# A change to a kernel

A Trainium2 kernel in Tile. Each change is traced through the code before it is run; then its result is given, and at the end why.

## The inputs

From the reference program:

~~~python
D_MODEL = 1024
BATCH = 1
SEQ = 256
DEPTH = 2
D_CONV = D_MODEL
CONV_WIDTH = 3
RET_HEADS = 4
RET_QK_DIM = 128
RET_V_DIM = 256
RET_QK = RET_HEADS * RET_QK_DIM
RET_V = RET_HEADS * RET_V_DIM
CHUNK = 128
ROPE_BASE = 10000.0
D_FF = 4 * D_MODEL
EPS = 1e-6
MAX_START = 1024
IN_SIZES = (D_CONV, D_CONV, D_CONV, RET_QK, RET_QK, RET_V, RET_V, D_MODEL, D_MODEL)
D_IN = 3 * D_CONV + 2 * RET_QK + 2 * RET_V + 2 * D_MODEL
kernel_name = "hybrid_conv_retention_gated_block"
_drawn_inputs = setup_inputs
def setup_inputs(seed: int = 0) -> dict:
    key = jax.random.key(seed)
    ks = jax.random.split(key, 14)
    f32 = jnp.float32
    def dense(k, fan_in, fan_out):
        return jax.random.normal(k, (DEPTH, fan_in, fan_out), f32) * (fan_in ** -0.5)
    def gain(k, shape):
        return 1.0 + 0.02 * jax.random.normal(k, shape, f32)
    x = jax.random.normal(ks[0], (BATCH, SEQ, D_MODEL), f32)
    start = jax.random.randint(ks[1], (BATCH, 1), 0, MAX_START, dtype=jnp.int32)
    positions = (start + jnp.arange(SEQ, dtype=jnp.int32)[None, :]).astype(jnp.int32)
    return {
        "x": x,
        "positions": positions,
        "norm_mix": gain(ks[2], (DEPTH, D_MODEL)),
        "w_in": dense(ks[3], D_MODEL, D_IN),
        "conv_w": jax.random.normal(ks[4], (DEPTH, CONV_WIDTH, D_CONV), f32) * (CONV_WIDTH ** -0.5),
        "w_conv_out": dense(ks[5], D_CONV, D_MODEL),
        "ret_norm": gain(ks[6], (DEPTH, RET_V)),
        "w_ret_out": dense(ks[7], RET_V, D_MODEL),
        "w_o": dense(ks[8], D_MODEL, D_MODEL),
        "norm_mlp": gain(ks[9], (DEPTH, D_MODEL)),
        "w_up": dense(ks[10], D_MODEL, D_FF),
        "w_down": dense(ks[11], D_FF, D_MODEL),
        "norm_final": gain(ks[12], (D_MODEL,)),
    }
def setup_inputs(seed=0):
    import zlib
    import numpy as np
    out = dict(_drawn_inputs(seed))
    spreads = {}
    factors = {'ret_norm': 6.841, 'norm_final': 8.36, 'norm_mlp': 3.237}
    for name, (base, spread) in spreads.items():
        noise = np.random.default_rng([zlib.crc32(name.encode()), seed]).standard_normal(out[name].shape)
        drawn = base * np.exp(spread * noise) if base else spread * noise
        out[name] = __import__('jax').numpy.asarray(drawn.astype(out[name].dtype))
    for name, factor in factors.items():
        out[name] = (out[name] * factor).astype(out[name].dtype)
    return out
~~~

## The kernel

This version passes the check below.

~~~python
import math
from contextlib import ExitStack
import numpy as np
import concourse.bass as bass
import concourse.tile as tile
from concourse import mybir
from concourse._compat import with_exitstack
from concourse.masks import make_identity
F32 = mybir.dt.float32
F32R = mybir.dt.float32r
BF16 = mybir.dt.bfloat16
I32 = mybir.dt.int32
AF = mybir.ActivationFunctionType
ALU = mybir.AluOpType
P = 128
D = 1024
T = 256
KT = D // P
DEPTH = 2
HEADS = 4
DFF = 4096
EPS = 1e-6
NPAIR = 4
BLK = KT * 2 * P
FIRST = (1, 1, 2, 4)
WARM = 8
Q0, K0, V0, G0, GA0, GB0 = 3072, 3584, 4096, 5120, 6144, 7168
IN_ORDER = (
    [("q", Q0), ("q", Q0 + 256), ("k", K0), ("k", K0 + 256)]
    + [("v", V0 + 256 * i) for i in range(4)]
    + [("g", G0 + 256 * i) for i in range(4)]
    + [(n, o + 256 * i) for i in range(4) for n, o in (("cc", 1024), ("cu", 2048), ("cb", 0))]
    + [("ga", GA0 + 256 * i) for i in range(4)]
    + [("gb", GB0 + 256 * i) for i in range(4)]
)
BLOCKS_PER_LAYER = 32 + 4 * 3 + 16 + 16
G_MIX, G_MLP, G_RET, W_CONV, PER_LAYER = 0, 8, 16, 24, 48
@with_exitstack
def trunk_kernel(ctx, tc, xT, pos, w, par, cst, mask, out):
    nc = tc.nc
    PS = bass.MemoryType.PSUM
    const = ctx.enter_context(tc.tile_pool(name="const", bufs=1))
    raw_p = ctx.enter_context(tc.tile_pool(name="raw", bufs=3))
    hi_p = ctx.enter_context(tc.tile_pool(name="whi", bufs=3))
    lo_p = ctx.enter_context(tc.tile_pool(name="wlo", bufs=3))
    s8 = ctx.enter_context(tc.tile_pool(name="s8", bufs=11))
    tmp = ctx.enter_context(tc.tile_pool(name="tmp", bufs=8))
    small = ctx.enter_context(tc.tile_pool(name="small", bufs=4))
    sums = ctx.enter_context(tc.tile_pool(name="sums", bufs=1))
    bc = ctx.enter_context(tc.tile_pool(name="bc", bufs=1))
    ps_main = ctx.enter_context(tc.tile_pool(name="ps_main", bufs=5, space=PS))
    ps_misc = ctx.enter_context(tc.tile_pool(name="ps_misc", bufs=3, space=PS))
    n_par = par.shape[1]
    x = const.tile([P, KT, T], F32, name="x")
    ident = const.tile([P, P], F32, name="ident")
    ones = const.tile([P, P], F32, name="ones")
    idle = const.tile([P, 2 * T], BF16, name="idle")
    par_sb = const.tile([P, n_par], F32, name="par_sb")
    cst_sb = const.tile([P, 2], F32, name="cst_sb")
    mask_sb = const.tile([P, HEADS, T], F32, name="mask_sb")
    cos_t = const.tile([P, T], F32, name="cos_t")
    sin_t = const.tile([P, T], F32, name="sin_t")
    def stile(name, dt=F32):
        return s8.tile([P, KT, T], dt, tag="s8", name=name)
    def t2(name, dt=F32):
        return tmp.tile([P, 2, T], dt, tag="tmp", name=name)
    def split_block(raw, hi, lo, s):
        nc.scalar.copy(hi[:, s], raw[:, s])
        nc.vector.tensor_tensor(out=lo[:, s], in0=raw[:, s], in1=hi[:, s].bitcast(F32), op=ALU.subtract)
    def block_tiles():
        raw = raw_p.tile([P, BLK], F32, tag="raw", name="raw")
        whi = hi_p.tile([P, BLK], F32R, tag="whi", name="whi")
        wlo = lo_p.tile([P, BLK], F32R, tag="wlo", name="wlo")
        return raw, whi, wlo
    def load_block(i):
        raw, whi, wlo = block_tiles()
        nc.sync.dma_start(out=raw, in_=w[i])
        for p in range(2):
            split_block(raw, whi, wlo, slice(p * BLK // 2, (p + 1) * BLK // 2))
        return whi, wlo
    cnt = [0]
    ready = []
    def next_block(width=2 * P):
        i = cnt[0]
        cnt[0] += 1
        parts = ready.pop() if ready else load_block(i)
        return tuple(t.rearrange("p (k n) -> p k n", n=width) for t in parts)
    waiting = []
    def later(n, fn, *args):
        waiting.append([cnt[0] + n, fn, args])
    def run_waiting(everything=False):
        while True:
            due = [e for e in waiting if everything or e[0] <= cnt[0]]
            if not due:
                return
            waiting.remove(due[0])
            due[0][1](*due[0][2])
    def three(o, a, b, s, e, skip=True):
        (ah, al), (bh, bl) = a, b
        nc.tensor.matmul(o, lhsT=ah, rhs=bh, start=s, stop=False, skip_group_check=skip)
        nc.tensor.matmul(o, lhsT=ah, rhs=bl, start=False, stop=False, skip_group_check=skip)
        nc.tensor.matmul(o, lhsT=al, rhs=bh, start=False, stop=e, skip_group_check=skip)
    def proj(act, n_blocks=1):
        ps = ps_main.tile([P, 2, T], F32, tag="mm", name="ps")
        for b in range(n_blocks):
            whi, wlo = next_block()
            ahi, alo = act[b]
            for k in range(KT):
                for j in range(2):
                    c = slice(j * P, (j + 1) * P)
                    three(
                        ps[:, j, :], (whi[:, k, c], wlo[:, k, c]), (ahi[:, k, :], alo[:, k, :]),
                        b == 0 and k == 0 and j == 0, b == n_blocks - 1 and k == KT - 1,
                    )
            run_waiting()
        return ps
    def proj_one(act, n_blocks=2):
        ps = ps_main.tile([P, T], F32, tag="mm", name="ps1")
        n = 2 * KT
        for b in range(n_blocks):
            whi, wlo = next_block(P)
            for k in range(n):
                ahi, alo = act[(b * n + k) // KT]
                three(
                    ps, (whi[:, k, :], wlo[:, k, :]), (ahi[:, k % KT, :], alo[:, k % KT, :]),
                    b == 0 and k == 0, b == n_blocks - 1 and k == n - 1,
                )
            run_waiting()
        return ps
    def proj_tokens(act):
        ps = ps_main.tile([P, 2, T], F32, tag="mm", name="ps")
        whi, wlo = next_block()
        ahi, alo = act
        for k in range(KT):
            for j in range(2):
                c = slice(j * P, (j + 1) * P)
                (o, s, e) = (ps[:, j, :], k == 0 and j == 0, k == KT - 1)
                nc.tensor.matmul(o, lhsT=ahi[:, k, c], rhs=whi[:, k, :], start=s, stop=False, skip_group_check=True)
                nc.tensor.matmul(o, lhsT=ahi[:, k, c], rhs=wlo[:, k, :], start=False, stop=False, skip_group_check=True)
                nc.tensor.matmul(o, lhsT=alo[:, k, c], rhs=whi[:, k, :], start=False, stop=e, skip_group_check=True)
        run_waiting()
        return ps
    def split(src, hi, lo):
        nc.scalar.copy(hi, src)
        nc.vector.tensor_tensor(out=lo, in0=src, in1=hi.bitcast(F32), op=ALU.subtract)
    def rsqrt(y, v, scale, alloc):
        m, a = alloc("rs_m"), alloc("rs_a")
        yi = y.bitcast(I32)
        nc.vector.tensor_scalar(out=m, in0=v, scalar1=scale, scalar2=EPS, op0=ALU.mult, op1=ALU.add)
        nc.vector.tensor_scalar(
            out=yi, in0=m.bitcast(I32), scalar1=-0.5, scalar2=float(0x5F3759DF), op0=ALU.mult, op1=ALU.add
        )
        for _ in range(3):
            nc.vector.tensor_tensor(out=a, in0=y, in1=y, op=ALU.mult)
            nc.vector.scalar_tensor_tensor(out=a, in0=a, scalar=-0.5, in1=m, op0=ALU.mult, op1=ALU.mult)
            nc.vector.scalar_tensor_tensor(out=y, in0=a, scalar=1.5, in1=y, op0=ALU.add, op1=ALU.mult)
    def column_sums(o, src):
        nc.tensor.matmul(o, lhsT=ones, rhs=src, start=True, stop=True)
    class Norm:
        def __init__(self, gain, name):
            self.gain, self.name = gain, name
            self.sum = sums.tile([P, 2, T], F32, tag="sum", name=f"{name}_sum")
            if gain is not None:
                self.hi = stile(f"{name}_hi", F32R)
                self.lo = stile(f"{name}_lo", F32R)
        def split(self, k):
            g = self.gain[:, k:k + 1]
            nc.scalar.activation(self.hi[:, k, :], x[:, k, :], AF.Copy, scale=g)
            nc.vector.scalar_tensor_tensor(
                out=self.lo[:, k, :], in0=x[:, k, :], scalar=g, in1=self.hi[:, k, :].bitcast(F32),
                op0=ALU.mult, op1=ALU.subtract,
            )
        def square(self, p):
            s = slice(2 * p, 2 * p + 2)
            if p == 0:
                nc.scalar.activation(self.sum, x[:, s, :], AF.Square)
            else:
                sq = t2("sq")
                nc.scalar.activation(sq, x[:, s, :], AF.Square)
                nc.gpsimd.tensor_tensor(out=self.sum, in0=self.sum, in1=sq, op=ALU.add)
        def pair(self, p):
            for k in (2 * p, 2 * p + 1):
                self.split(k)
            self.square(p)
        def total(self):
            nc.gpsimd.tensor_tensor(
                out=self.sum[:, 0, :], in0=self.sum[:, 0, :], in1=self.sum[:, 1, :], op=ALU.add
            )
            st = ps_misc.tile([P, T], F32, tag="misc", name=f"{self.name}_st")
            column_sums(st, self.sum[:, 0, :])
            return st
    def gains(layer, at, n=KT):
        o = layer * PER_LAYER + at
        return par_sb[:, o:o + n]
    def both(t):
        return t.unsqueeze(1).broadcast_to([t.shape[0], 2, T])
    nc.vector.memset(idle, 0.0)
    nc.scalar.dma_start(out=par_sb, in_=par)
    norm = Norm(gains(0, G_MIX), "mix0")
    first = block_tiles()
    k0 = 0
    for n in FIRST:
        s = slice(k0 * 2 * P, (k0 + n) * 2 * P)
        nc.sync.dma_start(out=x[:, k0:k0 + n, :], in_=xT[:, k0:k0 + n, :])
        nc.sync.dma_start(out=first[0][:, s], in_=w[0, :, s])
        k0 += n
    for k in range(KT):
        norm.split(k)
        split_block(*first, slice(k * 2 * P, (k + 1) * 2 * P))
    ready.append(first[1:])
    warm = ps_misc.tile([P, 2 * T], F32, tag="misc", name="warm")
    for _ in range(WARM):
        nc.tensor.matmul(warm, lhsT=idle[:, :P], rhs=idle, start=True, stop=True)
    nc.gpsimd.dma_start(out=cst_sb, in_=cst)
    pos_i = const.tile([P, T], I32, name="pos_i")
    nc.gpsimd.dma_start(out=pos_i, in_=pos.broadcast_to([P, T]))
    nc.gpsimd.dma_start(out=mask_sb, in_=mask)
    make_identity(nc, ident)
    nc.gpsimd.memset(ones, 1.0)
    def rotation_tables():
        ang, n_, r, u, v = (tmp.tile([P, T], F32, tag="tmp", name=nm) for nm in ("ang", "turns", "red", "sh", "ch"))
        nc.vector.tensor_copy(ang, pos_i)
        nc.vector.tensor_scalar(out=ang, in0=ang, scalar1=cst_sb[:, 0:1], scalar2=None, op0=ALU.mult)
        big = 12582912.0
        nc.vector.tensor_scalar(
            out=n_, in0=ang, scalar1=1.0 / (2 * math.pi), scalar2=big, op0=ALU.mult, op1=ALU.add
        )
        nc.vector.tensor_scalar(out=n_, in0=n_, scalar1=big, scalar2=None, op0=ALU.subtract)
        c1, c2 = 6.0, 0.28125
        c3 = float(np.float32(round((2 * math.pi - c1 - c2) * 2.0 ** 17) / 2.0 ** 17))
        c4 = float(np.float32(2 * math.pi - c1 - c2 - c3))
        src = ang
        for c in (c1, c2, c3, c4):
            nc.vector.scalar_tensor_tensor(out=r, in0=n_, scalar=-c, in1=src, op0=ALU.mult, op1=ALU.add)
            src = r
        nc.scalar.activation(u, r, AF.Sin, scale=0.5)
        nc.vector.tensor_scalar(out=r, in0=r, scalar1=-1.0, scalar2=None, op0=ALU.mult)
        nc.vector.scalar_tensor_tensor(out=n_, in0=r, scalar=-1.0, in1=r, op0=ALU.mult, op1=ALU.max)
        nc.vector.tensor_scalar(
            out=n_, in0=n_, scalar1=-0.5, scalar2=math.pi / 2, op0=ALU.mult, op1=ALU.add
        )
        nc.scalar.activation(v, n_, AF.Sin)
        nc.vector.tensor_tensor(out=sin_t, in0=u, in1=v, op=ALU.mult)
        nc.vector.tensor_scalar(
            out=sin_t, in0=sin_t, scalar1=cst_sb[:, 1:2], scalar2=None, op0=ALU.mult
        )
        nc.vector.tensor_tensor(out=cos_t, in0=u, in1=u, op=ALU.mult)
        nc.vector.tensor_scalar(out=cos_t, in0=cos_t, scalar1=-2.0, scalar2=1.0, op0=ALU.mult, op1=ALU.add)
    for layer in range(DEPTH):
        act = [(norm.hi, norm.lo)]
        rr, rr2, cosq, sinq, cosk, sink = (
            bc.tile([P, T], F32, tag=n, name=n) for n in ("rr", "rr2", "cosq", "sinq", "cosk", "sink")
        )
        def factors(norm=norm):
            rsqrt(rr, norm.total(), 1.0 / D, lambda n: tmp.tile([P, T], F32, tag="tmp", name=n))
            nc.vector.tensor_tensor(out=rr2, in0=rr, in1=rr, op=ALU.mult)
            nc.vector.tensor_tensor(out=cosq, in0=cos_t, in1=rr, op=ALU.mult)
            nc.vector.tensor_tensor(out=sinq, in0=sin_t, in1=rr, op=ALU.mult)
            nc.gpsimd.tensor_tensor(out=cosk, in0=cos_t, in1=rr2, op=ALU.mult)
            nc.gpsimd.tensor_tensor(out=sink, in0=sin_t, in1=rr2, op=ALU.mult)
        if layer == 0:
            def begin():
                for p in range(NPAIR):
                    norm.square(p)
                rotation_tables()
                factors()
            later(1, begin)
        else:
            later(1, factors)
        qk = stile("qk")
        vt = s8.tile([P, 2, HEADS, T], F32, tag="s8", name="vt")
        sg = stile("sg")
        ta = tb = None
        yc_hi, yc_lo = stile("yc_hi", F32R), stile("yc_lo", F32R)
        yr_hi = yr_lo = None
        sc = None
        seen = {}
        def rotate(p, ps, cosr, sinr):
            d = qk[:, 2 * p:2 * p + 2, :]
            nc.vector.tensor_tensor(out=d, in0=ps, in1=both(cosr), op=ALU.mult)
            w_ = t2("rot")
            nc.vector.tensor_tensor(out=w_[0:64], in0=ps[64:128], in1=both(sinr[64:128, :]), op=ALU.mult)
            nc.vector.tensor_tensor(out=w_[64:128], in0=ps[0:64], in1=both(sinr[0:64, :]), op=ALU.mult)
            nc.gpsimd.tensor_tensor(out=d, in0=d, in1=w_, op=ALU.add)
        def value(h, ps):
            mu = small.tile([P, 2], F32, tag="mu", name="mu")
            nc.vector.tensor_reduce(out=mu, in_=ps, axis=mybir.AxisListType.X, op=ALU.add)
            nc.vector.tensor_scalar(out=mu, in0=mu, scalar1=1.0 / T, scalar2=None, op0=ALU.mult)
            for c in range(2):
                nc.vector.tensor_scalar(
                    out=vt[:, c, h, :], in0=ps[:, c, :], scalar1=mu[:, c:c + 1], scalar2=None, op0=ALU.subtract
                )
        def gate(p, ps):
            gr, th = t2("gr"), t2("th")
            nc.vector.tensor_tensor(out=gr, in0=ps, in1=both(rr), op=ALU.mult)
            nc.scalar.activation(th, gr, AF.Tanh, scale=0.5)
            nc.vector.scalar_tensor_tensor(
                out=sg[:, 2 * p:2 * p + 2, :], in0=th, scalar=1.0, in1=gr, op0=ALU.add, op1=ALU.mult
            )
        def merge_gate(dst, p, ps):
            d = dst[:, 2 * p:2 * p + 2, :]
            nc.vector.tensor_tensor(out=d, in0=ps, in1=both(rr), op=ALU.mult)
            nc.scalar.activation(d, d, AF.Tanh, scale=0.5)
        def conv_in(p, ps_u, z):
            nc.vector.tensor_tensor(out=z, in0=ps_u, in1=z, op=ALU.mult)
            acc = t2("acc")
            for j in range(2):
                k = 2 * p + j
                w0, w1, w2 = (gains(layer, W_CONV + KT * i + k, 1) for i in range(3))
                nc.scalar.activation(acc[:, j, :], z[:, j, :], AF.Copy, scale=w2)
                nc.vector.scalar_tensor_tensor(
                    out=acc[:, j, 1:], in0=z[:, j, :T - 1], scalar=w1, in1=acc[:, j, 1:], op0=ALU.mult, op1=ALU.add
                )
                nc.vector.scalar_tensor_tensor(
                    out=acc[:, j, 2:], in0=z[:, j, :T - 2], scalar=w0, in1=acc[:, j, 2:], op0=ALU.mult, op1=ALU.add
                )
            nc.gpsimd.tensor_tensor(out=acc, in0=acc, in1=both(rr), op=ALU.mult)
            return acc
        def conv_out(p, ps_b, acc):
            y = t2("y")
            nc.vector.tensor_tensor(out=y, in0=ps_b, in1=acc, op=ALU.mult)
            s = slice(2 * p, 2 * p + 2)
            split(y, yc_hi[:, s, :], yc_lo[:, s, :])
        def scores(h):
            ps = ps_misc.tile([P, T + P], F32, tag="misc", name="sc_ps")
            q, k = qk[:, h, :], qk[:, HEADS + h, :]
            nc.tensor.matmul(ps[:, :T], lhsT=k[:, :P], rhs=q, start=True, stop=True)
            nc.tensor.matmul(ps[:, T:], lhsT=k[:, P:], rhs=q[:, P:], start=True, stop=True)
            nc.vector.tensor_tensor(out=sc[:, h, :T], in0=ps[:, :T], in1=mask_sb[:, h, :], op=ALU.mult)
            nc.vector.tensor_tensor(out=sc[:, h, T:], in0=ps[:, T:], in1=mask_sb[:, h, :P], op=ALU.mult)
        def mix_values(h):
            ps = ps_misc.tile([P, 2, T], F32, tag="misc", name="o_ps")
            for j in range(2):
                c = slice(j * P, (j + 1) * P)
                nc.tensor.matmul(
                    ps[:, j, :], lhsT=vt[:, 0, h, c], rhs=sc[:, h, :T], start=True, stop=False, skip_group_check=True
                )
                nc.tensor.matmul(
                    ps[:, j, P:], lhsT=vt[:, 1, h, c], rhs=sc[:, h, T:], start=False, stop=True, skip_group_check=True
                )
            sq = t2("osq")
            nc.scalar.activation(sq, ps, AF.Square)
            s = slice(2 * h, 2 * h + 2)
            nc.vector.tensor_tensor(out=sg[:, s, :], in0=ps, in1=sg[:, s, :], op=ALU.mult)
            nc.gpsimd.tensor_tensor(out=osq[:, h, :], in0=sq[:, 0, :], in1=sq[:, 1, :], op=ALU.add)
        def head_out(i):
            st = ps_misc.tile([P, 2, T], F32, tag="misc", name="var_ps")
            column_sums(st, osq[:, 2 * i:2 * i + 2, :])
            rs = t2("rs")
            rsqrt(rs, st, 1.0 / T, t2)
            for h in range(2 * i, 2 * i + 2):
                y = t2("yr")
                for j in range(2):
                    nc.vector.scalar_tensor_tensor(
                        out=y[:, j, :], in0=sg[:, 2 * h + j, :], scalar=hg[:, 2 * h + j:2 * h + j + 1],
                        in1=rs[:, h - 2 * i, :], op0=ALU.mult, op1=ALU.mult,
                    )
                s = slice(2 * h, 2 * h + 2)
                split(y, yr_hi[:, s, :], yr_lo[:, s, :])
        hg = small.tile([P, KT], F32, tag="hg", name="hg")
        nc.gpsimd.tensor_scalar(out=hg, in0=gains(layer, G_RET), scalar1=0.5, scalar2=None, op0=ALU.mult)
        z = acc = None
        for name, _ in IN_ORDER:
            n = seen[name] = seen.get(name, -1) + 1
            if name == "v":
                value(n, proj_tokens(act[0]))
                continue
            if name == "cc" and n == 0:
                sc = s8.tile([P, HEADS, T + P], F32, tag="s8", name="sc")
                for h in range(HEADS):
                    later(1 + h, scores, h)
            elif name == "cu" and n == 1:
                osq = s8.tile([P, HEADS, T], F32, tag="osq", bufs=1, name="osq")
                for h in range(HEADS):
                    later(1 + h, mix_values, h)
            elif name == "cc" and n == 3:
                yr_hi, yr_lo = stile("yr_hi", F32R), stile("yr_lo", F32R)
                later(1, head_out, 0)
                later(2, head_out, 1)
            ps = proj(act)
            if name == "q":
                rotate(n, ps, cosq, sinq)
            elif name == "k":
                rotate(n + 2, ps, cosk, sink)
            elif name == "g":
                gate(n, ps)
            elif name == "cc":
                z = t2("z")
                nc.vector.tensor_tensor(out=z, in0=ps, in1=both(rr2), op=ALU.mult)
            elif name == "cu":
                acc = conv_in(n, ps, z)
            elif name == "cb":
                conv_out(n, ps, acc)
            elif name == "ga":
                ta = stile("ta") if n == 0 else ta
                merge_gate(ta, n, ps)
            elif name == "gb":
                tb = stile("tb") if n == 0 else tb
                merge_gate(tb, n, ps)
        for p in range(NPAIR):
            s = slice(2 * p, 2 * p + 2)
            ps = proj([(yc_hi, yc_lo)])
            nc.vector.scalar_tensor_tensor(
                out=ta[:, s, :], in0=ta[:, s, :], scalar=1.0, in1=ps, op0=ALU.add, op1=ALU.mult
            )
        mg_hi, mg_lo = stile("mg_hi", F32R), stile("mg_lo", F32R)
        for p in range(NPAIR):
            s = slice(2 * p, 2 * p + 2)
            ps = proj([(yr_hi, yr_lo)])
            nc.vector.scalar_tensor_tensor(
                out=tb[:, s, :], in0=tb[:, s, :], scalar=1.0, in1=ps, op0=ALU.add, op1=ALU.mult
            )
            m = t2("m")
            nc.vector.tensor_tensor(out=m, in0=ta[:, s, :], in1=tb[:, s, :], op=ALU.add)
            split(m, mg_hi[:, s, :], mg_lo[:, s, :])
        norm = Norm(gains(layer, G_MLP), f"mlp{layer}")
        for p in range(NPAIR):
            s = slice(2 * p, 2 * p + 2)
            ps = proj([(mg_hi, mg_lo)])
            nc.vector.scalar_tensor_tensor(
                out=x[:, s, :], in0=ps, scalar=0.5, in1=x[:, s, :], op0=ALU.mult, op1=ALU.add
            )
            norm.pair(p)
        rr2 = bc.tile([P, T], F32, tag="rr2", name="rr2m")
        def mlp_factor(norm=norm, rr2=rr2):
            st = norm.total()
            nc.vector.tensor_scalar(out=rr2, in0=st, scalar1=1.0 / D, scalar2=EPS, op0=ALU.mult, op1=ALU.add)
            nc.vector.reciprocal(rr2, rr2)
        later(1, mlp_factor)
        ups = []
        for p in range(DFF // 256):
            if p % 4 == 0:
                ups.append((stile("u_hi", F32R), stile("u_lo", F32R)))
            s = slice(2 * (p % 4), 2 * (p % 4) + 2)
            ps = proj([(norm.hi, norm.lo)])
            rl = t2("rl")
            nc.scalar.activation(rl, ps, AF.Relu)
            u = t2("u")
            nc.gpsimd.tensor_tensor(out=u, in0=rl, in1=rl, op=ALU.mult)
            split(u, ups[-1][0][:, s, :], ups[-1][1][:, s, :])
        last = layer == DEPTH - 1
        norm = Norm(None if last else gains(layer + 1, G_MIX), f"mix{layer + 1}")
        for p in range(NPAIR - last):
            s = slice(2 * p, 2 * p + 2)
            ps = proj(ups, 4)
            d = t2("d")
            nc.vector.tensor_tensor(out=d, in0=ps, in1=both(rr2), op=ALU.mult)
            nc.vector.tensor_tensor(out=x[:, s, :], in0=x[:, s, :], in1=d, op=ALU.add)
            norm.pair(p) if not last else norm.square(p)
    gf = par_sb[:, DEPTH * PER_LAYER:DEPTH * PER_LAYER + KT]
    o = stile("o")
    st = ps_misc.tile([P, 2], F32, tag="misc", name="st")
    def sums_of(sq, start, stop):
        for c in range(2):
            nc.tensor.matmul(
                st[:, c:c + 1], lhsT=sq[:, c * P:(c + 1) * P], rhs=ones[:, 0:1],
                start=start and c == 0, stop=stop, skip_group_check=True,
            )
    def weigh(k):
        nc.scalar.activation(o[:, k, :], x[:, k, :], AF.Copy, scale=gf[:, k:k + 1])
    for k in range(KT - 2):
        weigh(k)
    nc.gpsimd.tensor_tensor(out=norm.sum[:, 0, :], in0=norm.sum[:, 0, :], in1=norm.sum[:, 1, :], op=ALU.add)
    later(2, sums_of, norm.sum[:, 0, :], True, False)
    for k in (KT - 2, KT - 1):
        ps = proj_one(ups)
        d, sq = (tmp.tile([P, T], F32, tag="tmp", name=n) for n in ("d1", "sq1"))
        nc.vector.tensor_tensor(out=d, in0=ps, in1=rr2, op=ALU.mult)
        nc.vector.tensor_tensor(out=x[:, k, :], in0=x[:, k, :], in1=d, op=ALU.add)
        nc.scalar.activation(sq, x[:, k, :], AF.Square)
        weigh(k)
        if k == KT - 2:
            later(1, sums_of, sq, False, False)
        else:
            sums_of(sq, False, True)
    r = small.tile([P, 2], F32, tag="r", name="r")
    rsqrt(r, st, 1.0 / D, lambda n: small.tile([P, 2], F32, tag=n, name=n))
    rb = ps_misc.tile([P, T], F32, tag="misc", name="rb")
    for c in range(2):
        nc.tensor.matmul(
            rb[:, c * P:(c + 1) * P], lhsT=r[:, c:c + 1].broadcast_to([P, P]), rhs=ident, start=True, stop=True
        )
    rs = tmp.tile([P, T], F32, tag="tmp", name="rs1")
    nc.scalar.copy(rs, rb)
    for k0, n, mul, store in (
        (0, 1, nc.gpsimd, nc.gpsimd), (2, 2, nc.vector, nc.sync), (1, 1, nc.gpsimd, nc.gpsimd),
        (4, 2, nc.vector, nc.scalar), (6, 2, nc.vector, nc.sync),
    ):
        s = slice(k0, k0 + n)
        src = rs if mul is nc.gpsimd else rb
        mul.tensor_tensor(out=o[:, s, :], in0=o[:, s, :], in1=src.unsqueeze(1).broadcast_to([P, n, T]), op=ALU.mult)
        store.dma_start(out=out[:, s, :], in_=o[:, s, :])
def _feature_tiles(a):
    a = a.reshape(a.shape[:-1] + (KT, P))
    return np.moveaxis(a, -1, 0)
def _blocks(w, starts, width=256):
    out = []
    for r in range(0, w.shape[0], D):
        out.append(
            np.stack([w[r:r + D, c:c + width].reshape(KT, P, width).transpose(1, 0, 2).reshape(P, -1) for c in starts])
        )
    return out
def _constants():
    half = P // 2
    freq = (10000.0 ** (-np.arange(half, dtype=np.float64) / half)).astype(np.float32)
    cst = np.empty((P, 2), np.float32)
    cst[:, 0] = np.concatenate([freq, freq])
    cst[:half, 1], cst[half:, 1] = 2.0, -2.0
    lg = np.log1p(-np.exp2(-5.0 - np.arange(HEADS, dtype=np.float64)))
    rel = np.arange(T)[None, :] - np.arange(P)[:, None]
    m = np.where(rel[:, None, :] >= 0, np.exp(lg[None, :, None] * np.maximum(rel, 0)[:, None, :]), 0.0)
    return cst, (m * P ** -0.5).astype(np.float32)
def kernel(x, positions, norm_mix, w_in, conv_w, w_conv_out, ret_norm, w_ret_out, w_o, norm_mlp, w_up, w_down, norm_final):
    import concourse.bacc as bacc
    from concourse.bass_utils import run_bass_kernel_spmd
    f = lambda a: np.asarray(a)
    x, positions = f(x), f(positions)
    xT = np.ascontiguousarray(x[0].T.reshape(KT, P, T).transpose(1, 0, 2))
    blocks = []
    quarter = [256 * i for i in range(NPAIR)]
    for l in range(DEPTH):
        blocks += _blocks(f(w_in)[l], [c for _, c in IN_ORDER])
        for m in (w_conv_out, w_ret_out, w_o):
            blocks += _blocks(f(m)[l], quarter)
        blocks += _blocks(f(w_up)[l], [256 * i for i in range(DFF // 256)])
        down = np.stack(_blocks(f(w_down)[l], quarter)).transpose(1, 0, 2, 3)
        if l == DEPTH - 1:
            down, tail = down[:NPAIR - 1], down[NPAIR - 1].reshape(2, 2, P, KT, 2, P)
            blocks.append(down.reshape(-1, P, BLK))
            blocks.append(tail.transpose(4, 0, 2, 1, 3, 5).reshape(-1, P, BLK))
        else:
            blocks.append(down.reshape(-1, P, BLK))
    w = np.concatenate(blocks)
    par = []
    for l in range(DEPTH):
        par += [_feature_tiles(f(a)[l]) for a in (norm_mix, norm_mlp, ret_norm)]
        par.append(_feature_tiles(f(conv_w)[l]).reshape(P, -1))
    par.append(_feature_tiles(f(norm_final)))
    cst, mask = _constants()
    arrays = {
        "xT": xT, "pos": positions.reshape(1, T), "w": w, "par": np.ascontiguousarray(np.concatenate(par, axis=1)),
        "cst": cst, "mask": mask,
    }
    nc = bacc.Bacc("TRN2", target_bir_lowering=False, num_devices=1)
    args = [
        nc.dram_tensor(n, a.shape, mybir.dt.from_np(a.dtype), kind="ExternalInput").ap() for n, a in arrays.items()
    ]
    args.append(nc.dram_tensor("out", (P, KT, T), F32, kind="ExternalOutput").ap())
    with tile.TileContext(nc) as tc:
        trunk_kernel(tc, *args)
    r = run_bass_kernel_spmd(nc, [arrays], core_ids=[0])
    o = r.results[0]["out"]
    return np.ascontiguousarray(o.transpose(1, 0, 2).reshape(D, T).T).reshape(1, T, D)
~~~

## The check

Each version is built for the chip and then run in the instruction-level simulator with its race detector on. The run must end, and the outputs must be finite and agree with the reference within bounds. A version can fail by a data race, a semaphore race, a deadlock, NaN or inf, wrong values, a read of memory that it has not written, or a refusal by the build. The simulator fills memory that was never written with NaN and refuses most reads of bytes that still belong to an earlier tile. Tile gives a tile its slot at its first write; tiles of one tag take their slots in the order in which the code first writes them, while other ready work may be reordered; a deadlock over slots is found when the kernel is built.

## Change 1, to the kernel above

~~~diff
--- before.py
+++ after.py
@@ -22,8 +22,8 @@
 EPS = 1e-6
 NPAIR = 4
 BLK = KT * 2 * P
-FIRST = (1, 1, 2, 4)
-WARM = 8
+FIRST = ((1, 1, 2, 4), (2, 2, 4))
+WARM = 9
 Q0, K0, V0, G0, GA0, GB0 = 3072, 3584, 4096, 5120, 6144, 7168
 IN_ORDER = (
     [("q", Q0), ("q", Q0 + 256), ("k", K0), ("k", K0 + 256)]
@@ -53,7 +53,10 @@
     n_par = par.shape[1]
     x = const.tile([P, KT, T], F32, name="x")
     ident = const.tile([P, P], F32, name="ident")
-    ones = const.tile([P, P], F32, name="ones")
+    eps = const.tile([P, 1], F32, name="eps")
+    eps2 = const.tile([P, 1], F32, name="eps2")
+    ones = const.tile([P, P], F32R, name="ones")
+    ones_f = const.tile([P, P], F32, name="ones_f")
     idle = const.tile([P, 2 * T], BF16, name="idle")
     par_sb = const.tile([P, n_par], F32, name="par_sb")
     cst_sb = const.tile([P, 2], F32, name="cst_sb")
@@ -143,6 +146,10 @@
     def split(src, hi, lo):
         nc.scalar.copy(hi, src)
         nc.vector.tensor_tensor(out=lo, in0=src, in1=hi.bitcast(F32), op=ALU.subtract)
+    def newton(y, a, m):
+        nc.vector.tensor_tensor(out=a, in0=y, in1=y, op=ALU.mult)
+        nc.vector.scalar_tensor_tensor(out=a, in0=a, scalar=-0.5, in1=m, op0=ALU.mult, op1=ALU.mult)
+        nc.vector.scalar_tensor_tensor(out=y, in0=a, scalar=1.5, in1=y, op0=ALU.add, op1=ALU.mult)
     def rsqrt(y, v, scale, alloc):
         m, a = alloc("rs_m"), alloc("rs_a")
         yi = y.bitcast(I32)
@@ -151,11 +158,12 @@
             out=yi, in0=m.bitcast(I32), scalar1=-0.5, scalar2=float(0x5F3759DF), op0=ALU.mult, op1=ALU.add
         )
         for _ in range(3):
-            nc.vector.tensor_tensor(out=a, in0=y, in1=y, op=ALU.mult)
-            nc.vector.scalar_tensor_tensor(out=a, in0=a, scalar=-0.5, in1=m, op0=ALU.mult, op1=ALU.mult)
-            nc.vector.scalar_tensor_tensor(out=y, in0=a, scalar=1.5, in1=y, op0=ALU.add, op1=ALU.mult)
+            newton(y, a, m)
     def column_sums(o, src):
-        nc.tensor.matmul(o, lhsT=ones, rhs=src, start=True, stop=True)
+        hi, lo = (tmp.tile(list(src.shape), F32R, tag="tmp", name=n) for n in ("sum_hi", "sum_lo"))
+        split(src, hi, lo)
+        nc.tensor.matmul(o, lhsT=ones, rhs=hi, start=True, stop=False)
+        nc.tensor.matmul(o, lhsT=ones, rhs=lo, start=False, stop=True)
     class Norm:
         def __init__(self, gain, name):
             self.gain, self.name = gain, name
@@ -195,28 +203,38 @@
     def both(t):
         return t.unsqueeze(1).broadcast_to([t.shape[0], 2, T])
     nc.vector.memset(idle, 0.0)
+    nc.vector.memset(eps, EPS)
+    nc.scalar.activation(eps2, eps, AF.Square)
     nc.scalar.dma_start(out=par_sb, in_=par)
     norm = Norm(gains(0, G_MIX), "mix0")
-    first = block_tiles()
+    begun = [block_tiles() for _ in FIRST]
     k0 = 0
-    for n in FIRST:
+    for n in FIRST[0]:
         s = slice(k0 * 2 * P, (k0 + n) * 2 * P)
         nc.sync.dma_start(out=x[:, k0:k0 + n, :], in_=xT[:, k0:k0 + n, :])
-        nc.sync.dma_start(out=first[0][:, s], in_=w[0, :, s])
+        nc.sync.dma_start(out=begun[0][0][:, s], in_=w[0, :, s])
+        k0 += n
+    k0 = 0
+    for n in FIRST[1]:
+        s = slice(k0 * 2 * P, (k0 + n) * 2 * P)
+        nc.sync.dma_start(out=begun[1][0][:, s], in_=w[1, :, s])
         k0 += n
     for k in range(KT):
         norm.split(k)
-        split_block(*first, slice(k * 2 * P, (k + 1) * 2 * P))
-    ready.append(first[1:])
+        split_block(*begun[0], slice(k * 2 * P, (k + 1) * 2 * P))
+    for k in range(0, KT, 2):
+        split_block(*begun[1], slice(k * 2 * P, (k + 2) * 2 * P))
+    ready.extend(b[1:] for b in reversed(begun))
     warm = ps_misc.tile([P, 2 * T], F32, tag="misc", name="warm")
     for _ in range(WARM):
         nc.tensor.matmul(warm, lhsT=idle[:, :P], rhs=idle, start=True, stop=True)
-    nc.gpsimd.dma_start(out=cst_sb, in_=cst)
+    make_identity(nc, ident)
+    nc.gpsimd.memset(ones_f, 1.0)
+    nc.gpsimd.tensor_copy(ones, ones_f)
     pos_i = const.tile([P, T], I32, name="pos_i")
-    nc.gpsimd.dma_start(out=pos_i, in_=pos.broadcast_to([P, T]))
-    nc.gpsimd.dma_start(out=mask_sb, in_=mask)
-    make_identity(nc, ident)
-    nc.gpsimd.memset(ones, 1.0)
+    def late_loads():
+        nc.sync.dma_start(out=cst_sb, in_=cst)
+        nc.sync.dma_start(out=pos_i, in_=pos.broadcast_to([P, T]))
     def rotation_tables():
         ang, n_, r, u, v = (tmp.tile([P, T], F32, tag="tmp", name=nm) for nm in ("ang", "turns", "red", "sh", "ch"))
         nc.vector.tensor_copy(ang, pos_i)
@@ -260,13 +278,18 @@
             nc.gpsimd.tensor_tensor(out=sink, in0=sin_t, in1=rr2, op=ALU.mult)
         if layer == 0:
             def begin():
+                late_loads()
                 for p in range(NPAIR):
                     norm.square(p)
                 rotation_tables()
-                factors()
             later(1, begin)
-        else:
-            later(1, factors)
+            later(2, nc.sync.dma_start, mask_sb, mask)
+        lag = 3 if layer == 0 else 2
+        scaled_from = cnt[0] + lag
+        later(lag, factors)
+        def scaled(fn, *args):
+            later(max(scaled_from - cnt[0], 0), fn, *args)
+            run_waiting()
         qk = stile("qk")
         vt = s8.tile([P, 2, HEADS, T], F32, tag="s8", name="vt")
         sg = stile("sg")
@@ -379,9 +402,9 @@
                 later(2, head_out, 1)
             ps = proj(act)
             if name == "q":
-                rotate(n, ps, cosq, sinq)
+                scaled(rotate, n, ps, cosq, sinq)
             elif name == "k":
-                rotate(n + 2, ps, cosk, sink)
+                scaled(rotate, n + 2, ps, cosk, sink)
             elif name == "g":
                 gate(n, ps)
             elif name == "cc":
@@ -436,16 +459,15 @@
             rl = t2("rl")
             nc.scalar.activation(rl, ps, AF.Relu)
             u = t2("u")
-            nc.gpsimd.tensor_tensor(out=u, in0=rl, in1=rl, op=ALU.mult)
+            nc.gpsimd.tensor_tensor(out=u, in0=rl, in1=both(rr2), op=ALU.mult)
+            nc.gpsimd.tensor_tensor(out=u, in0=u, in1=rl, op=ALU.mult)
             split(u, ups[-1][0][:, s, :], ups[-1][1][:, s, :])
         last = layer == DEPTH - 1
         norm = Norm(None if last else gains(layer + 1, G_MIX), f"mix{layer + 1}")
         for p in range(NPAIR - last):
             s = slice(2 * p, 2 * p + 2)
             ps = proj(ups, 4)
-            d = t2("d")
-            nc.vector.tensor_tensor(out=d, in0=ps, in1=both(rr2), op=ALU.mult)
-            nc.vector.tensor_tensor(out=x[:, s, :], in0=x[:, s, :], in1=d, op=ALU.add)
+            nc.vector.tensor_tensor(out=x[:, s, :], in0=ps, in1=x[:, s, :], op=ALU.add)
             norm.pair(p) if not last else norm.square(p)
     gf = par_sb[:, DEPTH * PER_LAYER:DEPTH * PER_LAYER + KT]
     o = stile("o")
@@ -453,43 +475,44 @@
     def sums_of(sq, start, stop):
         for c in range(2):
             nc.tensor.matmul(
-                st[:, c:c + 1], lhsT=sq[:, c * P:(c + 1) * P], rhs=ones[:, 0:1],
+                st[:, c:c + 1], lhsT=sq[:, c * P:(c + 1) * P], rhs=ones_f[:, 0:1],
                 start=start and c == 0, stop=stop, skip_group_check=True,
             )
     def weigh(k):
         nc.scalar.activation(o[:, k, :], x[:, k, :], AF.Copy, scale=gf[:, k:k + 1])
     for k in range(KT - 2):
         weigh(k)
+    nc.scalar.activation(eps2, eps, AF.Sqrt)
     nc.gpsimd.tensor_tensor(out=norm.sum[:, 0, :], in0=norm.sum[:, 0, :], in1=norm.sum[:, 1, :], op=ALU.add)
     later(2, sums_of, norm.sum[:, 0, :], True, False)
     for k in (KT - 2, KT - 1):
         ps = proj_one(ups)
-        d, sq = (tmp.tile([P, T], F32, tag="tmp", name=n) for n in ("d1", "sq1"))
-        nc.vector.tensor_tensor(out=d, in0=ps, in1=rr2, op=ALU.mult)
-        nc.vector.tensor_tensor(out=x[:, k, :], in0=x[:, k, :], in1=d, op=ALU.add)
+        sq = tmp.tile([P, T], F32, tag="tmp", name="sq1")
+        nc.vector.tensor_tensor(out=x[:, k, :], in0=ps, in1=x[:, k, :], op=ALU.add)
         nc.scalar.activation(sq, x[:, k, :], AF.Square)
         weigh(k)
         if k == KT - 2:
             later(1, sums_of, sq, False, False)
         else:
             sums_of(sq, False, True)
-    r = small.tile([P, 2], F32, tag="r", name="r")
-    rsqrt(r, st, 1.0 / D, lambda n: small.tile([P, 2], F32, tag=n, name=n))
+    m, r, a = (small.tile([P, 2], F32, tag=n, name=n) for n in ("fin_m", "fin_r", "fin_a"))
+    nc.scalar.activation(r, st, AF.Sqrt, scale=1.0 / D, bias=eps)
+    nc.vector.tensor_scalar(out=m, in0=st, scalar1=1.0 / D, scalar2=EPS, op0=ALU.mult, op1=ALU.add)
+    nc.vector.reciprocal(r, r)
+    newton(r, a, m)
     rb = ps_misc.tile([P, T], F32, tag="misc", name="rb")
     for c in range(2):
         nc.tensor.matmul(
             rb[:, c * P:(c + 1) * P], lhsT=r[:, c:c + 1].broadcast_to([P, P]), rhs=ident, start=True, stop=True
         )
-    rs = tmp.tile([P, T], F32, tag="tmp", name="rs1")
-    nc.scalar.copy(rs, rb)
-    for k0, n, mul, store in (
-        (0, 1, nc.gpsimd, nc.gpsimd), (2, 2, nc.vector, nc.sync), (1, 1, nc.gpsimd, nc.gpsimd),
-        (4, 2, nc.vector, nc.scalar), (6, 2, nc.vector, nc.sync),
-    ):
+    k0 = 0
+    for i, n in enumerate((1, 2, 2, 2, 1)):
         s = slice(k0, k0 + n)
-        src = rs if mul is nc.gpsimd else rb
-        mul.tensor_tensor(out=o[:, s, :], in0=o[:, s, :], in1=src.unsqueeze(1).broadcast_to([P, n, T]), op=ALU.mult)
-        store.dma_start(out=out[:, s, :], in_=o[:, s, :])
+        nc.vector.tensor_tensor(
+            out=o[:, s, :], in0=o[:, s, :], in1=rb.unsqueeze(1).broadcast_to([P, n, T]), op=ALU.mult
+        )
+        (nc.scalar if i % 2 else nc.sync).dma_start(out=out[:, s, :], in_=o[:, s, :])
+        k0 += n
 def _feature_tiles(a):
     a = a.reshape(a.shape[:-1] + (KT, P))
     return np.moveaxis(a, -1, 0)
~~~

### Trace

**Step 1. The hunks in order.**
- `FIRST` becomes two tuples; `WARM` goes from 8 to 9.
- `eps`, `eps2`, F32R `ones` and F32 `ones_f` go into `const`.
- `newton` is factored out of `rsqrt`. `column_sums` splits its source into two F32R `tmp` tiles and accumulates two matmuls in one `misc` bank.
- Prologue: two blocks are preloaded. cst, pos and mask move to the sync queue, issued later.
- `factors` runs at lag 3 or 2; `rotate` goes through `scaled`.
- MLP: `rr2` is applied to `u`, no longer to the down output.
- Tail: Sqrt, reciprocal and one Newton step; five stores on sync and scalar.

**Step 2. Space.** Does SBUF still hold?
- const before: x 8192, ident 512, ones 512, idle 1024, par 104*4 = 416, cst 32 padded, mask 4096, cos, sin and pos 3072. Sum 17856.
- raw, whi, wlo: 9*8192 = 73728. s8: 11*8192 = 90112, osq 4096. tmp: 8*2048 = 16384. sums 2048. bc 6144.
- small: five tags (mu, hg, and r/rs_m/rs_a or fin_m/fin_r/fin_a), each 4*32 = 128, give 640.
- Before: 211008. Added: 32 + 32 + 512 = 576, giving 211584. The Trainium skill gives about 208 KiB usable. It fits with about 1,200 bytes to spare.

**Step 3. Preloaded blocks.** Can the wrong block be popped?
- `begun[0][0]` receives `w[0]` in pieces 1,1,2,4 (8 of 8 k slices) and `begun[1][0]` receives `w[1]` in 2,2,4 (8).
- The splits cover k = 0..7 of block 0 and pairs 0,2,4,6 of block 1.
- `ready.extend(b[1:] for b in reversed(begun))` leaves [block 1, block 0]; `pop()` gives block 0 at i=0 and block 1 at i=1. At i=2 `ready` is empty and `load_block(2)` reads `w[2]`.
- Raw slots used are 2 of 3, first written in order 0, 1, 2. The sequence matches the weight order.

**Step 4. Late loads.** Is any constant read before its load is traced?
- Layer 0 registers `begin` at threshold 1, the mask DMA at 2 and `factors` at 3.
- q0 brings cnt to 1. `begin` calls `late_loads()` first, then the squares, then `rotation_tables`, which reads `pos_i` and `cst_sb`. The writes precede the reads in code, so the dependencies are recorded.
- The mask load runs at cnt 2 with `mask_sb, mask` as out and in. Its first reader is `scores`, registered at "cc" n=0 after 12 blocks.
- All three are plain same-dtype copies, which HWDGE allows; the zero step is on the source of pos, and a source may repeat.

**Step 5. Deferred rotation, layer 0.** Could `rotate` read `cosq` before `factors` writes it?
- After q0, cnt=1: `later(max(3-1,0))` gives threshold 3. After q1, cnt=2: threshold 3 again.
- k0 brings cnt to 3. The list is [factors, rotate0, rotate1], and `due[0]` takes list order, so `factors` goes first. Then k0's own rotate has delay 0 and runs in `scaled`'s `run_waiting()`. k1 does the same.
- PSUM: ps of q0, q1 and k0 are held together, 3 of 5 `mm` banks.
- Each entry carries its own n, ps and tables. `qk` is bound before any rotate runs and is not rebound until the next layer.

**Step 6. Layer 1.** lag 2 from cnt c: q0's rotate has threshold c+2, and q1's proj runs `factors`, then rotate0. rotate1 follows at once. Other readers of `rr` and `rr2` (gate, conv) come later. The single `sum` slot is next first-written by the MLP norm, long after `total()`. `factors(norm=norm)` holds the right norm.

**Step 7. `column_sums`.** Are shapes, dtypes and bits right?
- `total` passes [128,256], `head_out` passes [128,2,256]: 512 fp32, exactly one bank.
- The hi matmul has `start=True` over the full output, clearing and setting the bits; the lo matmul with `start=False` adds at the same addresses.
- Both operands are F32R. `ones` is written by `nc.gpsimd.tensor_copy(ones, ones_f)` in SBUF after `memset(ones_f)`; the value 1.0 is exact.
- hi + lo keeps nearly full precision, as lo holds the residual.

**Step 8. `tmp` slots.** Can two more tiles close a cycle over 8 slots?
- The fullest place is `head_out` inside a cu or cb proj: z or acc is live, then sum_hi and sum_lo, which end at two matmuls already traced. Then rs, rs_m, rs_a and two yr: at most 8 even if nothing were freed among them.
- `rotation_tables` uses 5, before `factors`. Each release that these tiles need depends only on earlier code, so no cycle forms.

**Step 9. MLP algebra.** Is `rr2` written before its new read?
- `later(1, mlp_factor)` fires inside the first up proj, before `u` is formed. `both(rr2)` names the tile rr2m, filled by `reciprocal`.
- u = relu(h)²·rr2 per token, and the down projection is linear over features, so adding ps alone equals the old ps*rr2. `proj_one` dropped the factor too, so it is applied exactly once.
- GpSimd reads only SBUF here: `rl`, `rr2`, `u`.

**Step 10. Tail.**
- `sums_of` now reads F32 `ones_f` beside F32 `sq`; only c=0 of the first call starts, and column 1's bits are cleared by it.
- `eps2` is written from the memset `eps` and never read. `bias=eps` is a [P,1] SBUF operand.
- r = sqrt(st/D+eps), reciprocal, then Newton with m = st/D+eps. The Sqrt error of some tens of ULP shrinks quadratically. `m` is written before `newton` reads it.
- ScalarE and VectorE both read `st` in one bank; Tile serializes same-bank pairs of engines.
- Stores: 1+2+2+2+1 = 8 slices. `rb` is the only PSUM input of each VectorE multiply, and GpSimd no longer needs the copy `rs`.

**Step 11. Weighing.** No fault was followed to a failure. The riskiest new access is the deferred `rotate` reading `cosq`/`sinq`; `later(lag, factors)`, placed before any `scaled` call, closes it through list order. Lesser risks are the SBUF margin of about 1,200 bytes and the builder's acceptance of the F32R copy on GpSimd. The forecast is that the version will pass.

Verdict before the run: it passes the check (chance of passing: 88 in 100).

### Result

The version passed the check.

## Why change 1 passed

A near version read memory that it had not written, or went out of bounds:

~~~text
RuntimeError: Attempt to read data for sbuf tensor cosq_183 (id: 30) accessed memory that's uninitialized
~~~

From that version to this one:

~~~diff
--- before.py
+++ after.py
@@ -285,5 +285,10 @@
             later(1, begin)
             later(2, nc.sync.dma_start, mask_sb, mask)
-        later(3, factors)
+        lag = 3 if layer == 0 else 2
+        scaled_from = cnt[0] + lag
+        later(lag, factors)
+        def scaled(fn, *args):
+            later(max(scaled_from - cnt[0], 0), fn, *args)
+            run_waiting()
         qk = stile("qk")
         vt = s8.tile([P, 2, HEADS, T], F32, tag="s8", name="vt")
@@ -398,7 +403,7 @@
             ps = proj(act)
             if name == "q":
-                rotate(n, ps, cosq, sinq)
+                scaled(rotate, n, ps, cosq, sinq)
             elif name == "k":
-                rotate(n + 2, ps, cosk, sink)
+                scaled(rotate, n + 2, ps, cosk, sink)
             elif name == "g":
                 gate(n, ps)
~~~

The riskiest place is the delayed `factors`. In layer 0, `lag = 3` means it is traced only inside the third `proj`, while q0 and q1 come out of `proj` at cnt 1 and 2. `scaled` gives both rotations threshold 3, through `later(max(scaled_from - cnt[0], 0), fn, *args)`. `later(lag, factors)` is appended first, and `run_waiting` takes `due[0]`, so at cnt 3 `factors` writes `cosq` and `sinq` before either rotation reads them. k0 and k1 then rotate at once. In layer 1 the lag is 2: q1's `proj` runs `factors`, then q0's rotation. Three projection outputs wait at most, in 5 `mm` slots.

The near version had `later(3, factors)` but still called `rotate(n, ps, cosq, sinq)` straight after `proj(act)`. At q0, cnt is 1, so the read of `cosq` stood in the code ahead of its only write. The message reports exactly that: `cosq_183` read while uninitialized. It does not name the reader; layer 0's q0 rotation is likely. The rule comes from the code and the message: a dependency can order a read only after a write already traced. In the kernel before the change `later(1, factors)`, or `factors()` at the end of `begin`, ran inside q0's own `proj`, which protected the direct call.

The trace in hindsight. The forecast was right. Step 5 decided it, with the list order of `factors` ahead of both held rotations; step 6 did the same for layer 1. Step 8 is false in "inside a cu or cb proj": `head_out` 0 runs inside the `proj` of cc n=3 and `head_out` 1 inside that of cu n=3, so only `z` can be live there, never `acc`. Its bound of 8 tiles still holds. The SBUF sum recounts to 211584 bytes, about 1,200 below what is usable. The pass settles, for the build and simulator, the two doubts left in step 11: the space margin and the F32R `tensor_copy` on GpSimd. A run on a chip was not run.

To carry over. When a change postpones the code that writes a table, list every direct reader of that table and check that each is traced after the write, in every layer and for the first trips.
